# A change to a kernel

A Trainium2 kernel in Tile. Each change is traced through the code before it is run; then its result is given, and at the end why.

## The inputs

From the reference program:

~~~python
D_MODEL = 1024
BATCH = 1
SEQ = 1024
DEPTH = 1
HEAD_DIM = 64
HEADS_PER_GROUP = 8
DILATED_GROUPS = ((128, 1), (512, 4), (2048, 16))
N_GROUPS = len(DILATED_GROUPS)
N_ATTN_HEADS = N_GROUPS * HEADS_PER_GROUP
ATTN_W = N_ATTN_HEADS * HEAD_DIM
ATTN_OUT_W = HEADS_PER_GROUP * HEAD_DIM
BLOCK = 128
REL_BUCKETS = 32
REL_MAX_DISTANCE = 2048
CONV_CHANNELS = D_MODEL
CONV_WIDTH = 31
FFN_HIDDEN = -(-8 * D_MODEL // (3 * 256)) * 256
IN_W = 3 * ATTN_W + 2 * CONV_CHANNELS + 2 * D_MODEL
RMS_EPS = 1e-6
LN_EPS = 1e-5
NEG_INF = -1e30
GRID_W = 64
CTX_LEN = 256
DN_HEADS = 4
DN_HEAD_DIM = 128
DN_WIDTH = DN_HEADS * DN_HEAD_DIM
SHORT_CONV = 5
CHUNK = 64
POOL_GROUPS = 4
POOL_WINDOWS = (2, 4, 8, 16)
POOL_WIDTH = D_MODEL - DN_WIDTH
POOL_GROUP_DIM = POOL_WIDTH // POOL_GROUPS
MIX_WIDTH = DN_WIDTH + POOL_WIDTH
D_FF = 128 * ((8 * D_MODEL // 3 + 127) // 128)
FFN_CONV = 3
N_MOD = 6
NORM_EPS = 1e-6
Q_OFF = 0
K_OFF = DN_WIDTH
V_OFF = 2 * DN_WIDTH
Z_OFF = 3 * DN_WIDTH
def setup_inputs(seed=0):
    out = dict(first_inputs(seed))
    for name, value in second_inputs(seed + 1).items():
        if name != "x":
            out[name + "_2"] = value
    return out
def setup_inputs(seed=0):
    import zlib
    import numpy as np
    out = dict(_drawn_inputs(seed))
    spreads = {}
    factors = {'b_glu': 2.982,
     'b_conv_ln': 3.563,
     'ctx_2': 8.0,
     'c_ctx_2': 8.0,
     'b_mod_2': 3.167,
     'g_pre_mix_2': 5.62,
     'g_post_mix_2': 6.984,
     'g_pre_ffn_2': 4.368,
     'g_post_ffn_2': 6.555,
     'a_log_2': 5.176,
     'o_norm_2': 8.0,
     'pool_scale_2': 7.162}
    for name, (base, spread) in spreads.items():
        noise = np.random.default_rng([zlib.crc32(name.encode()), seed]).standard_normal(out[name].shape)
        drawn = base * np.exp(spread * noise) if base else spread * noise
        out[name] = jnp.asarray(drawn.astype(out[name].dtype))
    for name, factor in factors.items():
        out[name] = (out[name] * factor).astype(out[name].dtype)
    return out
~~~

## The kernel

This version passes the check below. Parts that the changes do not touch are left out, as marked.

~~~python
import math
from types import SimpleNamespace
from contextlib import ExitStack, contextmanager
import numpy as np
import concourse.bass as bass
import concourse.tile as tile
from concourse import mybir
from concourse.masks import make_identity
F32 = mybir.dt.float32
F32R = mybir.dt.float32r
AF = mybir.ActivationFunctionType
ALU = mybir.AluOpType
AX = mybir.AxisListType
PSUM = bass.MemoryType.PSUM
DRAM = bass.MemoryType.DRAM
ADD, SUB, MUL = ALU.add, ALU.subtract, ALU.mult
S = 1024
D = 1024
DIL = (1, 4, 16)
NEG = -1e30
FG = (4, 3, 3, 3, 3, 3, 3)
NYA = 6
WIDE = (0, 0, 0, 1)
BS = 16 * 128 + 16
CH = 8 * BS
NHID = 22
CTX = 256
WINDOWS = (2, 4, 8, 16)
COLS = {}
_n = 0
for _name, _w in (
    ("g_pre_mix", 8), ("b_glu", 16), ("w_dw", 248), ("b_dw", 8), ("g_conv_ln", 8), ("b_conv_ln", 8),
    ("b_conv_out", 8), ("g_post_mix", 8), ("g_pre_ffn", 8), ("g_post_ffn", 8),
    ("g_pre_mix_2", 8), ("g_post_mix_2", 8), ("g_pre_ffn_2", 8), ("g_post_ffn_2", 8),
    ("b_mod_2", 48), ("conv_qkv_2", 60), ("conv_ffn_2", 66), ("pool_scale_2", 4), ("o_norm_2", 1),
):
    COLS[_name] = (_n, _w)
    _n += _w
NCOLS = _n
class Kern:
    def __init__(self, tc, es, I, out, dbg=None):
        self.tc, self.nc, self.I, self.out, self.dbg = tc, tc.nc, I, out, dbg
        p = lambda name, bufs, **kw: es.enter_context(tc.tile_pool(name=name, bufs=bufs, **kw))
        self.const = p("const", 1)
        self.big = p("big", 54)
        self.wr = p("wr", 3)
        self.ws = p("ws", 4)
# ... lines 48 to 51 left out
        self.tags = {}
        self.bg, self.cond, self.ticking = [], [], False
    def a(self, dt=F32, name="a"):
        return self.big.tile([128, 512], dt, tag="a", name=name)
    def t(self, name="t", tag=None, bufs=4):
        if name in self.tags:
            return self.ph.tile([128, 512], F32, tag=name, name=name, bufs=self.tags[name])
        if tag is None:
            return self.tmp.tile([128, 512], F32, tag="t", name=name)
        return self.upool.tile([128, 512], F32, tag=tag, name=name, bufs=bufs)
    @contextmanager
    def phase(self, **tags):
        old = getattr(self, "ph", None), self.tags
        with self.tc.tile_pool(name="ph", bufs=1) as self.ph:
            self.tags = tags
            yield
        self.ph, self.tags = old
    def sm(self, n, name="sm"):
        return self.small.tile([128, n], F32, tag=f"sm{n}", name=name)
    def px(self, name="px", tag="x"):
        return self.psx.tile([128, 512], F32, tag=tag, name=name)
    @contextmanager
    def banks(self, **tags):
        with self.tc.tile_pool(name="psx", bufs=1, space=PSUM) as pool:
            self.psx = SimpleNamespace(tile=lambda shape, dt, tag, name: pool.tile(shape, dt, tag=tag, name=name, bufs=tags[tag]))
            yield
    def pm(self, name="pm"):
        return self.psm.tile([128, 512], F32, tag="m", name=name)
    def col(self, name, i):
        o = COLS[name][0] + i
        return self.cols[:, o:o + 1]
    def free(self, where):
        print("FREE", where, tile.free_sbuf_bytes_per_partition(self.tc))
    @contextmanager
    def later(self, n):
        self.tc.cur_priority += n
        yield
        self.tc.cur_priority -= n
    def tick(self):
        if self.ticking:
            return
        self.ticking = True
        for gens in (self.bg, self.cond):
            for g in list(gens):
                try:
                    next(g)
                except StopIteration:
                    gens.remove(g)
        self.ticking = False
    def flush(self, gens=None):
        gens = self.bg if gens is None else gens
        while gens:
            self.tick()
    def pin(self, ins):
        self.tc.keep_in_program_order(ins)
    def dump(self, name, ap):
        if self.dbg is not None and name in self.dbg:
            self.nc.sync.dma_start(self.dbg[name], ap)
    def wload(self, src, nk=4):
        nc = self.nc
        n = nk * 128
        raw = self.wr.tile([128, 512], F32, tag="wr", name="raw")
        hi = self.ws.tile([128, 512], F32R, tag="wh", name="whi")
        lo = self.ws.tile([128, 512], F32R, tag="wl", name="wlo")
        nc.sync.dma_start(raw[:, :n], src)
        nc.scalar.activation(hi[:, :n], raw[:, :n], AF.Copy)
        nc.gpsimd.tensor_tensor(out=lo[:, :n], in0=raw[:, :n], in1=hi[:, :n].bitcast(F32), op=SUB)
        return hi, lo
    def lin(self, src, acts, ns=(0, 1), order=None, ncol=512):
        nc = self.nc
        order = order or list(range(len(acts)))
        ps = [self.pm("lin") for _ in ns]
        for k0 in range(0, len(order), 4):
            ks = order[k0:k0 + 4]
            assert ks == list(range(ks[0], ks[0] + len(ks)))
            hi, lo = self.wload(src[:, ks[0] * 128:(ks[-1] + 1) * 128], len(ks))
            for p, n in zip(ps, ns):
                for i, k in enumerate(ks):
                    c = slice(i * 128, i * 128 + 128)
                    xh, xl = acts[k][n]
                    first, last = k0 + i == 0, k0 + i == len(order) - 1
                    nc.tensor.matmul(p[:, :ncol], hi[:, c], xh, start=first, stop=False)
                    nc.tensor.matmul(p[:, :ncol], lo[:, c], xh, start=False, stop=False)
                    nc.tensor.matmul(p[:, :ncol], hi[:, c], xl, start=False, stop=last)
                self.tick()
        return ps
    def split(self, src, eng=None):
        nc = self.nc
        hi, lo = self.a(F32R, "hi"), self.a(F32R, "lo")
        nc.scalar.activation(hi, src, AF.Copy)
        (eng or nc.vector).tensor_tensor(out=lo, in0=src, in1=hi.bitcast(F32), op=SUB)
        return hi, lo
    def addsq(self, acc, src, first):
        nc = self.nc
        if first:
            nc.scalar.activation(acc, src, AF.Square)
        else:
            sq = self.t("sq")
            nc.scalar.activation(sq, src, AF.Square)
            nc.vector.tensor_tensor(out=acc, in0=acc, in1=sq, op=ADD)
    def rstd_steps(self, acc, eps, ncol=512):
        nc = self.nc
        nb = ncol // 128
        ps = self.px("ss")
        for b in range(nb):
            mm = nc.tensor.matmul(ps[:, b:b + 1], acc[:, b * 128:(b + 1) * 128], self.ones[:, 0:1], start=True, stop=True)
            if b == 0:
                self.pin(mm)
        v, r = self.sm(4, "v"), self.sm(4, "r")
        nc.vector.tensor_scalar(out=v[:, :nb], in0=ps[:, :nb], scalar1=1.0 / D, scalar2=eps, op0=MUL, op1=ADD)
        nc.gpsimd.tensor_tensor(out=r[:, :nb], in0=v[:, :nb], in1=self.mhalf[:, :nb], op=ALU.pow)
        yield
        rb = self.px("rb")
        for b in range(nb):
            mm = nc.tensor.matmul(rb[:, b * 128:(b + 1) * 128], r[:, b:b + 1].to_broadcast([128, 128]), self.ident,
                                  start=True, stop=True)
            if b == 0:
                self.pin(mm)
        return rb
    def rstd(self, acc, eps):
        return self.drain(self.rstd_steps(acc, eps))
    def setup(self):
        nc, c = self.nc, self.const
        self.cols = c.tile([128, NCOLS], F32, name="cols")
        nc.sync.dma_start(self.cols, self.I["cols"])
        self.ident = c.tile([128, 128], F32, name="ident")
        make_identity(nc, self.ident)
        self.ones = c.tile([128, 128], F32, name="ones")
        nc.vector.memset(self.ones, 1.0)
        self.mean = c.tile([128, 128], F32, name="mean")
        nc.vector.memset(self.mean, 1.0 / D)
        self.mhalf = c.tile([128, 16], F32, name="mhalf")
        nc.vector.memset(self.mhalf, -0.5)
        self.hb = c.tile([128, 16], F32, name="hb")
        o = COLS["b_glu"][0]
        nc.vector.tensor_scalar(out=self.hb, in0=self.cols[:, o:o + 16], scalar1=0.5, scalar2=None, op0=MUL)
        self.mod, self.modc = c.tile([128, 48], F32, name="mod"), c.tile([128, 16], F32, name="modc")
        self.gs1, self.gsc, self.gs2, self.gp1, self.gp2 = (c.tile([128, 8], F32, name=n) for n in ("gs1", "gsc", "gs2", "gp1", "gp2"))
        self.hon = c.tile([128, 1], F32, name="hon")
        nc.vector.tensor_scalar(out=self.hon, in0=self.col("o_norm_2", 0), scalar1=0.5, scalar2=None, op0=MUL)
        self.hln = c.tile([128, 8], F32, name="hln")
        o = COLS["b_conv_ln"][0]
        nc.vector.tensor_scalar(out=self.hln, in0=self.cols[:, o:o + 8], scalar1=0.5, scalar2=None, op0=MUL)
    def bias_vectors(self):
        nc = self.nc
        tab = self.small.tile([32, 24], F32, tag="tab", name="tab")
        nc.sync.dma_start(tab, self.I["rel_bias_table"])
        self.vec = []
        for g in range(3):
            oh = self.t("oh", "s")[:32, :384]
            nc.sync.dma_start(oh, self.I["onehot"][g])
            mk = self.t("mk", "bias")[:8, :384]
            nc.sync.dma_start(mk, self.I["maskvec"][g])
            ps = self.px("bv")
            nc.tensor.matmul(ps[:8, :384], tab[:, 8 * g:8 * g + 8], oh, start=True, stop=True)
            sb = mk
            nc.vector.tensor_tensor(out=sb, in0=ps[:8, :384], in1=mk, op=ADD)
            d = self.dram.tile([8, 128, 384], F32, name=f"vec{g}")
            with self.later(300 + 400 * g):
                nc.sync.dma_start(d, sb[:, None, :].to_broadcast([8, 128, 384]))
            self.vec.append(d)
    def load_in(self):
        nc, I = self.nc, self.I
        self.xn = xn = []
        for n in range(2):
            xn.append([self.a(name="x") for _ in range(8)])
            for k in range(8):
                nc.sync.dma_start(xn[n][k], I["xT"][k, :, n * 512:(n + 1) * 512])
# ... lines 220 to 232 left out
    def glu(self, i):
        nc, I = self.nc, self.I
        up = self.upool.tile([128, 1056], F32, tag="up", name="up")
# ... lines 236 to 246 left out
        with self.later(6000):
            cv = self.upool.tile([128, 1024], F32, tag="cv", name="cv", bufs=1)
# ... lines 249 to 262 left out
    def order(self, g, ps, n, tiles):
        if g == 0:
            return [(ps, tiles[n])]
        dil = DIL[g]
        m = 512 // dil
        v = ps.rearrange("p (m c) -> p c m", c=dil)
        hc = dil // 2
        return [(v[:, ct * hc:(ct + 1) * hc, :],
                 tiles[ct].rearrange("p (c b m) -> p c b m", c=hc, b=2)[:, :, n, :]) for ct in range(2)]
    def proj(self, g, mtile, scale):
        nc = self.nc
        tiles = [self.a(name="qk0"), self.a(name="qk1")]
        for n, p in enumerate(self.lin(self.I["w_in"][mtile], self.h)):
            for s, d in self.order(g, p, n, tiles):
                nc.scalar.activation(d, s, AF.Copy, scale=scale)
        return tiles
# ... lines 279 to 319 left out
    def attn_block(self, g, hh, b, keys, q, k, v, bias):
# ... lines 321 to 324 left out
        st = self.ost.tile([128, 4, 66], F32, tag="st", name="st")
# ... lines 326 to 370 left out
    def zgate(self, m0, m, zd):
        nc = self.nc
        for n, p in enumerate(self.lin(self.I["w_in"][m0 + m], self.h)):
            t = self.t("z")
            nc.scalar.activation(t, p, AF.Tanh, scale=0.5)
            nc.sync.dma_start(zd[m, n], t)
# ... lines 377 to 402 left out
    def merge_heads(self):
        nc = self.nc
        self.oT = [[(self.a(F32R, "oh"), self.a(F32R, "ol")) for _ in range(2)] for _ in range(4)]
        for t in range(8):
            O = self.ost.tile([128, 3, 8, 66], F32, tag="O", name="O", bufs=2)
            for g in range(3):
                nc.sync.dma_start(O[:, g].rearrange("p h d -> p (h d)"), self.od[g][t * 128:(t + 1) * 128, :])
            M, L, E = (self.small.tile([128, 3, 8], F32, tag=f"mg{x}", name="mg") for x in range(3))
# ... lines 411 to 442 left out
    def mixer_out(self):
        nc, I = self.nc, self.I
        p1 = [[None, None] for _ in range(8)]
        for m in range(8):
            for n, p in enumerate(self.lin(I["w_attn_out"][m], self.oT)):
                th = self.t("za")
                nc.sync.dma_start(th, self.zad[m, n])
                p1[m][n] = self.yp.tile([128, 512], F32, tag="y", name="p1")
# ... lines 451 to 457 left out
        mg = [[None, None] for _ in range(8)]
# ... lines 459 to 502 left out
    def ffn(self, h, win, wout, hidden, gpost, xsrc, xdst, finish, background=None):
        nc, I = self.nc, self.I
# ... lines 505 to 507 left out
        for gi, gn in enumerate(FG):
# ... lines 509 to 518 left out
            for n in range(2) if last else (None,):
                acc = self.a(name="acc") if last else None
                hd = next(hid)
                for m in range(8):
                    ns = (0, 1) if n is None else (n,)
                    for nn, p in zip(ns, self.lin(I[wout][m, :, i0 * 128:(i0 + gn) * 128], hd, ns)):
                        if gi == 0:
                            ys[m][nn] = self.a(name="y") if 2 * m + nn < NYA else self.yp.tile([128, 512], F32, tag="y", name="y")
# ... lines 527 to 557 left out
    def block1(self):
        nc, I, tc = self.nc, self.I, self.tc
        dt = lambda name, shape: self.dram.tile(shape, F32, name=name)
        self.s0d = dt("s0d", [4, 2, 128, 128])
        self.x1d, self.x2d = dt("x1d", [8, 2, 128, 512]), dt("x2d", [8, 2, 128, 512])
        with ExitStack() as es:
            es.enter_context(self.banks(x=4))
            es.enter_context(self.phase(mo=1, mo2=1))
            self.upool = es.enter_context(tc.tile_pool(name="upool", bufs=2))
            self.ost = es.enter_context(tc.tile_pool(name="ost", bufs=2))
            cs = es.enter_context(tc.tile_pool(name="cs", bufs=1))
            self.csum = [cs.tile([128, 512], F32, name=f"csum{n}") for n in range(2)]
# ... lines 570 to 593 left out
        half = lambda d: (lambda k, n: d[k, n])
        h2, fin = self.norm_to(lambda k: self.col("g_pre_ffn", k))
        with ExitStack() as es:
            es.enter_context(self.banks(x=4))
            es.enter_context(self.phase(acc2=2, xr=4, sq=2))
            self.yp = es.enter_context(tc.tile_pool(name="yp", bufs=16))
# ... lines 600 to 603 left out
        with ExitStack() as es:
            es.enter_context(self.banks(x=3, g=1))
            self.yp = es.enter_context(tc.tile_pool(name="yp", bufs=16 - NYA))
# ... lines 607 to 609 left out
    def norm_to(self, gain, shift=None):
        nc = self.nc
        h = [[None, None] for _ in range(8)]
        def fin(xs, n, rb):
            for k in range(8):
                x = xs[k]
                nc.vector.scalar_tensor_tensor(out=x, in0=x, scalar=gain(k), in1=rb, op0=MUL, op1=MUL)
                if shift is None:
                    h[k][n] = self.split(x)
                else:
                    h[k][n] = self.split_add(x, shift(k))
        return h, fin
    def split_add(self, x, shift, n=512):
        nc = self.nc
        hi, lo = self.a(F32R, "hi"), self.a(F32R, "lo")
        nc.scalar.activation(hi[:, :n], x[:, :n], AF.Identity, bias=shift, scale=1.0)
        nc.vector.scalar_tensor_tensor(out=lo[:, :n], in0=x[:, :n], scalar=shift, in1=hi[:, :n].bitcast(F32), op0=ADD, op1=SUB)
        return hi, lo
    def condition(self):
        with self.tc.tile_pool(name="cp", bufs=1) as self.cp:
            yield from self.modulation()
        with self.tc.tile_pool(name="dpc", bufs=1) as self.dp:
            yield from self.context()
    def modulation(self):
        nc, I = self.nc, self.I
        cc = []
        for i in range(2):
            t = self.cp.tile([128, 1024], F32, name=f"c{i}")
            src = I["cc"]
            nc.sync.dma_start(t, bass.AP(tensor=src.tensor, offset=src.offset + i * 1024, ap=[[0, 128], [1, 1024]]))
            th = self.cp.tile([128, 1024], F32, tag="wm", name="th", bufs=2)
# ... lines 641 to 644 left out
        for j in range(48):
            w = self.cp.tile([128, 1024], F32, tag="wm", name="wm", bufs=2)
            nc.sync.dma_start(w, I["w_mod"][j])
            for i in ((1, 0) if j < 16 else (0,)):
                dst = (self.mod, self.modc)[i]
                junk = w if i == 0 else self.cp.tile([128, 1024], F32, tag="junk", name="junk")
# ... lines 651 to 665 left out
    def pool_proj(self, n):
        nc, I = self.nc, self.I
        for gi in range(4):
            p, = self.lin(I["w_in_2"][17 + gi], self.h3, (n,))
            u = self.t("u")
            nc.scalar.activation(u, p, AF.Copy)
            nc.sync.dma_start(self.pud[gi, n], u)
    def pool_mixer(self, marks):
        nc, I, tc = self.nc, self.I, self.tc
        marks = [marks[i] for i in (5, 7, 8, 9)]
        for gi, w in enumerate(WINDOWS):
            hw, cw = w // 2, 64 + w
            p1 = self.bp.tile([128, 16, 80], F32, tag="p1", name="p1")
            p2 = self.bp.tile([128, 32, 64], F32, tag="p2", name="p2")
# ... lines 680 to 684 left out
            for n in range(2):
                u = self.bp.tile([128, 512], F32, tag="u", name="u", bufs=6)
# ... lines 687 to 704 left out
            pw = self.bp.tile([128, 128], F32, tag="pw", name="pw")
# ... lines 706 to 717 left out
    def dn_consts(self):
        nc, I, pool = self.nc, self.I, self.dp
        self.tri = [pool.tile([128, 128], F32, name=f"tri{d}") for d in range(2)]
        self.dmask = [pool.tile([128, 128], F32, name=f"dmask{d}") for d in range(2)]
        self.mmask = pool.tile([128, 4, 64], F32, name="mmask")
# ... lines 723 to 726 left out
        self.ad = pool.tile([128, 2, 8], F32, name="ad")
# ... lines 728 to 732 left out
    def dn_dram(self):
        self.ub = [self.dram.tile([16, CH], F32, name=f"ub{i}") for i in range(3)]
        self.bd = [[self.dram.tile([16, CH], F32, name=f"bd{i}{j}") for j in range(2)] for i in range(3)]
    def dn_zero(self, t):
        nc = self.nc
        z = self.t("zero")
        nc.gpsimd.memset(z, 0.0)
        for c in range(4):
            nc.sync.dma_start(t[4 * c:4 * c + 4, :16384].rearrange("u (r c) -> r u c", c=128), z.rearrange("p (u c) -> p u c", u=4))
    @staticmethod
    def diag16(t, u0, n):
        return bass.AP(tensor=t.tensor, offset=t.offset + u0 * CH, ap=[[BS, 8 * n], [128, 16], [1, 16]])
    def gates(self, *args):
        return self.drain(self.gates_steps(*args))
    def gates_steps(self, acts, nch, pool, tag):
        nc, I = self.nc, self.I
        ncol = min(nch * 128, 512)
        for n, p in enumerate(self.lin(I["w_in_2"][16], acts, range(nch * 128 // ncol), None, ncol)):
# ... lines 751 to 755 left out
            for b in range(ncol // 128):
                c = n * ncol // 128 + b
                mm = nc.tensor.transpose(ps[:, c * 16:(c + 1) * 16], gT[:16, b * 128:(b + 1) * 128], self.ident[:16, :16])
                if b == 0:
                    self.pin(mm)
        T = lambda name: pool.tile([128, nch, 8], F32, name=name + tag)
        G = pool.tile([128, nch, 16], F32, name="G" + tag)
        nc.vector.tensor_copy(G.rearrange("p c g -> p (c g)"), ps[:, :nch * 16])
        ts, tt, stt = nc.vector.tensor_scalar, nc.vector.tensor_tensor, nc.vector.scalar_tensor_tensor
        beta, x, e, s, s2, pl, g = (T(n) for n in ("beta", "gx", "ge", "gs", "gs2", "gpl", "gg"))
        nc.scalar.activation(beta, G[:, :, 0:8], AF.Exp, scale=-1.0)
        ts(out=beta, in0=beta, scalar1=1.0, scalar2=None, op0=ADD)
        nc.vector.reciprocal(beta, beta)
        tt(out=x, in0=G[:, :, 8:16], in1=self.ad[:, 1, None, :].to_broadcast([128, nch, 8]), op=ADD)
        stt(out=e, in0=x, scalar=-1.0, in1=x, op0=MUL, op1=ALU.max)
# ... lines 771 to 788 left out
        yield
        pc = self.px("gc")
        w = nch * 4
        for i, (lhs, src) in enumerate(((self.tri, g1), (self.tri, g2), ((self.ones, self.ones), g1), ((self.ones, self.ones), g2))):
            for d in range(2):
                o = (2 * i + d) * w
                mm = nc.tensor.matmul(pc[:, o:o + w], lhs[d], src[:, :, 4 * d:4 * d + 4], start=True, stop=True)
                if o == 0:
                    self.pin(mm)
        D4 = lambda name: pool.tile([128, 2, nch, 4], F32, name=name + tag)
        f = lambda t: t.rearrange("p d c h -> p (d c h)")
        c1, c2, eg, neg, kd, et, bt = (D4(n) for n in ("c1", "c2", "eg", "neg", "kd", "et", "bt"))
        nc.vector.tensor_copy(f(c1), pc[:, :2 * w])
        nc.vector.tensor_copy(f(c2), pc[:, 2 * w:4 * w])
# ... lines 803 to 811 left out
        for d in range(2):
            nc.vector.tensor_copy(bt[:, d], beta[:, :, 4 * d:4 * d + 4])
        rows = self.dram.tile([3, 2 * w, 128], F32, name=f"rows{tag}")
        yield
        pr = self.px("gr")
        rs = self.t("rs")
        for i, t in enumerate((c1, c2, bt)):
            mm = nc.tensor.transpose(pr[:2 * w, i * 128:(i + 1) * 128], f(t), self.ident)
            if i == 0:
                self.pin(mm)
        nc.scalar.activation(rs[:2 * w, :384], pr[:2 * w, :384], AF.Copy)
        for i in range(3):
            nc.sync.dma_start(rows[i], rs[:2 * w, i * 128:(i + 1) * 128])
        return dict(c1=c1, c2=c2, eg=eg, neg=neg, kd=kd, et=et, bt=bt, rows=rows, nch=nch)
    def row_bcast(self, gt, i, d, h, c0, cn, name):
        r = self.t(name)
        src = gt["rows"]
        nc = self.nc
        off = src.offset + ((i * 2 + d) * gt["nch"] + c0) * 4 * 128 + h * 128
        nc.sync.dma_start(r[:, :cn * 128].rearrange("p (c i) -> p c i", i=128),
                          bass.AP(tensor=src.tensor, offset=off, ap=[[0, 128], [512, cn], [1, 128]]))
        return r
    def qkv_proj(self, mt, acts, ntok):
        nc = self.nc
        cp = self.dp.tile([128, ntok + 4], F32, tag="cpad", name="cpad", bufs=2 if ntok > 512 else 1)
        nc.gpsimd.memset(cp[:, 0:2], 0.0)
        nc.gpsimd.memset(cp[:, 2 + ntok:4 + ntok], 0.0)
        ncol = min(ntok, 512)
        for n, p in enumerate(self.lin(self.I["w_in_2"][mt], acts, range(ntok // ncol), None, ncol)):
            nc.scalar.activation(cp[:, 2 + n * ncol:2 + (n + 1) * ncol], p[:, :ncol], AF.Copy)
        return cp
    def conv5(self, mt, cp, ntok):
        nc = self.nc
        ncol = min(ntok, 512)
        o = COLS["conv_qkv_2"][0] + 5 * mt
        out = []
        for n in range(ntok // ncol):
            y = self.a(name="yT")[:, :ncol]
            b = n * ncol
            nc.vector.tensor_scalar(out=y, in0=cp[:, b:b + ncol], scalar1=self.cols[:, o:o + 1], scalar2=None, op0=MUL)
            for j in range(1, 5):
                nc.vector.scalar_tensor_tensor(out=y, in0=cp[:, b + j:b + j + ncol], scalar=self.cols[:, o + j:o + j + 1],
                                               in1=y, op0=MUL, op1=ADD)
            th = self.t("th2")[:, :ncol]
# ... lines 856 to 859 left out
    def to_tok(self, y, w):
        ps = self.px("tt")
        for b in range(w // 128):
            mm = self.nc.tensor.transpose(ps[:, b * 128:(b + 1) * 128], y[:, b * 128:(b + 1) * 128], self.ident)
            if b == 0:
                self.pin(mm)
        return ps
    def l2(self, y, w, scale):
# ... lines 868 to 883 left out
        fT = self.a(name="fT")
        nc.scalar.activation(fT[:, :w], p2[:, :w], AF.Copy)
        return tok, fT
    def qkv_rest(self, key, h, cp, ntok, R):
# ... lines 888 to 890 left out
        for y in self.conv5("qkv".index(key) * 4 + h, cp, ntok):
            yield
            if key == "v":
                ps = self.to_tok(y, w)
                v = self.a(name="vt")
                nc.scalar.activation(v[:, :w], ps[:, :w], AF.Copy, scale=0.5)
                R["vt"].append(v)
            else:
                tok, fT = yield from self.l2(y, w, 1.0 if key == "k" else 128.0 ** -0.5)
                if key == "k":
                    R["kt"].append(tok)
                R[key + "T"].append(fT)
    def dn_scores(self, h, R, gt, with_q, ub):
        nc = self.nc
        nch = gt["nch"]
        cg = min(nch, 4)
        ng = nch // cg
        w = cg * 128
        V = lambda t: t[:, :w].rearrange("p (c i) -> p c i", i=128)
        T4 = lambda tag, bufs: self.dp.tile([128, w], F32, tag=tag, name=tag, bufs=bufs)
        U = {}
        for g in range(ng):
            kT = R["kT"][g]
            kk = self.px("kk")
            for c in range(cg):
                cs = slice(c * 128, (c + 1) * 128)
                mm = nc.tensor.matmul(kk[:, cs], kT[:, cs], kT[:, cs], start=True, stop=True)
                if c == 0:
                    self.pin(mm)
            if with_q:
                kq = self.px("kq")
                for c in range(cg):
                    cs = slice(c * 128, (c + 1) * 128)
                    nc.tensor.matmul(kq[:, cs], kT[:, cs], R["qT"][g][:, cs], start=True, stop=True)
            for d in range(2):
                E = self.row_bcast(gt, 0, d, h, g * cg, cg, "E")
                F = self.row_bcast(gt, 1, d, h, g * cg, cg, "F")
                for c in range(cg):
                    cs = slice(c * 128, (c + 1) * 128)
                    nc.vector.scalar_tensor_tensor(out=E[:, cs], in0=E[:, cs], scalar=gt["c1"][:, d, g * cg + c, h:h + 1],
                                                   in1=self.dmask[d], op0=SUB, op1=ADD)
                    nc.vector.scalar_tensor_tensor(out=E[:, cs], in0=F[:, cs], scalar=gt["c2"][:, d, g * cg + c, h:h + 1],
                                                   in1=E[:, cs], op0=SUB, op1=ADD)
                nc.scalar.activation(E[:, :w], E[:, :w], AF.Exp)
                u = T4("U", 6 if ng > 1 else 2)
                nc.vector.tensor_tensor(out=u, in0=kk[:, :w], in1=E[:, :w], op=MUL)
                U[d, g] = u
                u0 = d * nch + g * cg
                nc.sync.dma_start(ub[u0:u0 + cg, :16384].rearrange("u (j i) -> j u i", i=128), V(u))
                if with_q:
                    a = T4("A", 2)
                    nc.vector.tensor_tensor(out=a, in0=kq[:, :w], in1=E[:, :w], op=MUL)
                    nc.sync.dma_start(self.dnd["A"][h, d, g], a)
                yield
        return U
    def dn_inverse(self, h, U, gt, with_q, ub, bd, wide=False):
        nc = self.nc
        nch = gt["nch"]
        cg = min(nch, 4)
        ng = nch // cg
        w = cg * 128
        V = lambda t: t[:, :w].rearrange("p (c i) -> p c i", i=128)
        T4 = lambda tag, bufs: self.dp.tile([128, w], F32, tag=tag, name=tag, bufs=bufs)
        X, T = {}, {}
        yield
        sy, Y, N0 = (self.dp.tile([128, 16, 16], F32, tag=n, name=n, bufs=1) for n in ("sy", "Y", "N0"))
        tm = self.dp.tile([128, 15, 15], F32, tag="tm", name="tm", bufs=1)
        m = 8 * nch
        if nch == 8:
            parts, dmas = [slice(0, 128)], [(slice(0, 128), 0, 16)]
        else:
            parts = [slice(64 * d, 64 * d + m) for d in range(2)]
            dmas = [(parts[d], d * nch, nch) for d in range(2)]
        be = self.dp.tile([128, 16], F32, tag="be", name="be", bufs=2)
        rows = gt["rows"]
        for p, u0, n in dmas:
            nc.sync.dma_start(sy[p], self.diag16(ub, u0, n))
            nc.sync.dma_start(be[p], bass.AP(tensor=rows.tensor, offset=rows.offset + (4 * nch + u0) * 512 + h * 128,
                                             ap=[[512, n], [16, 8], [1, 16]]))
# ... lines 970 to 981 left out
                nc.vector.tensor_reduce(out=Y[p, i, 0:i], in_=tm[p, 0:i, 0:i], op=ADD, axis=AX.X)
        for p in parts:
            nc.vector.tensor_copy(sy[p], Y[p].rearrange("p r c -> p c r"))
        for i, (f, b) in enumerate(((Y, sy), (sy, Y))):
            for d, src in ((0, f), (1, b)):
                nc.sync.dma_start(self.diag16(bd[i], d * nch, nch), src[64 * d:64 * d + m])
        units = [(d, g) for g in range(ng) for d in range(2)]
        for d, g in units:
            T[d, g], X[d, g] = T4("T", 2 * ng), T4("X", 2 * ng)
            u0 = d * nch + g * cg
            for t, src in ((T[d, g], bd[0]), (X[d, g], bd[1])):
                nc.sync.dma_start(V(t), src[u0:u0 + cg, :16384].rearrange("u (j i) -> j u i", i=128))
        for _ in range(4):
            yield
        for lv in range(3):
            for us in [units] if wide else (units[:2], units[2:])[:ng]:
                its = [self.dn_merge(lv, d, cg, U[d, g], T[d, g], X[d, g], wide and g, lambda c, d=d, g=g: gt["bt"][:, d, g * cg + c, h:h + 1])
                       for d, g in us]
                for _ in range(3 if lv < 2 else 2):
                    for it in its:
                        next(it)
                    yield
        for d, g in units:
            bt = gt["bt"][:, d, g * cg:(g + 1) * cg, h]
            nc.gpsimd.tensor_tensor(out=V(X[d, g]), in0=V(X[d, g]), in1=bt[:, :, None].to_broadcast([128, cg, 128]), op=MUL)
            if with_q:
                nc.sync.dma_start(self.dnd["X"][h, d, g], X[d, g])
        return X
    def dn_merge(self, lv, d, cg, U, T, X, extra, beta):
        nc = self.nc
        w = cg * 128
        bank = self.pm("mg") if extra else self.px("mg", "g") if cg == 4 or d == 0 else self.px("mg")
        G = self.dp.tile([128, w], F32, tag="G", name="G", bufs=2)
        def mm(c, *args):
            x = nc.tensor.matmul(*args, start=True, stop=True)
            if c == 0:
                self.pin(x)
        if lv == 2:
            a, b = (slice(0, 64), slice(64, 128))[::1 - 2 * d]
            at = lambda c, s: slice(c * 128 + s.start, c * 128 + s.stop)
            for c in range(cg):
                mm(c, bank[b, c * 64:c * 64 + 64], U[a, at(c, b)], T[a, at(c, a)])
            for c in range(cg):
                nc.vector.tensor_scalar(out=G[b, c * 64:c * 64 + 64], in0=bank[b, c * 64:c * 64 + 64], scalar1=beta(c)[b],
                                        scalar2=-1.0, op0=MUL, op1=MUL)
            yield
            for c in range(cg):
                mm(c, bank[a, 256 + c * 64:320 + c * 64], G[b, c * 64:c * 64 + 64], X[b, at(c, b)])
            nc.scalar.activation(X[a, :].rearrange("p (c i) -> p c i", i=128)[:, :, b],
                                 bank[a, 256:256 + cg * 64].rearrange("p (c i) -> p c i", i=64), AF.Copy)
            yield
            return
        bs = (16, 32)[lv]
        nq = 64 // bs
        cols = lambda t, odd: t.rearrange("p (q two b) -> p q two b", two=2, b=bs)[:, :, odd, :]
        one = lambda t, c, odd: cols(t[:, c * 128:(c + 1) * 128], odd)
        sel, oth = d, 1 - d
        half = lambda i: bank[:, i * 256:i * 256 + cg * 64].rearrange("p (q b) -> p q b", b=bs)
        for c in range(cg):
            mm(c, half(0)[:, c * nq:(c + 1) * nq], U[:, c * 128:(c + 1) * 128], one(T, c, sel))
        nc.gpsimd.memset(G, 0.0)
        mk = self.mmask[:, 2 * d + lv, :].rearrange("p (q b) -> p q b", b=bs)
        for c in range(cg):
            nc.vector.scalar_tensor_tensor(out=one(G, c, sel), in0=half(0)[:, c * nq:(c + 1) * nq], scalar=beta(c), in1=mk, op0=MUL, op1=MUL)
        yield
        for c in range(cg):
            mm(c, half(1)[:, c * nq:(c + 1) * nq], G[:, c * 128:(c + 1) * 128], one(X, c, oth))
        nc.vector.tensor_tensor(out=cols(X, oth), in0=cols(X, oth), in1=half(1), op=ADD)
        yield
        for c in range(cg):
            x = nc.tensor.transpose(bank[:, c * 128:(c + 1) * 128], X[:, c * 128:(c + 1) * 128], self.ident)
            if c == 0:
                self.pin(x)
        nc.scalar.activation(T[:, :w], bank[:, :w], AF.Copy)
        yield
    def dn_scan(self, h, d, R, gt, X, A, S, out):
        nc = self.nc
        nch = gt["nch"]
        cg = min(nch, 4)
        Q = lambda tag, bufs=4 if out is not None else 2: self.dp.tile([128, 128], F32, tag=tag, name=tag, bufs=bufs)
        for c in (range(nch) if d == 0 else range(nch - 1, -1, -1)):
            g, cs = c // cg, slice((c % cg) * 128, (c % cg) * 128 + 128)
            col = lambda n: gt[n][:, d, c, h:h + 1]
            kdt = Q("kdt")
            nc.scalar.activation(kdt, R["kt"][g][:, cs], AF.Copy, scale=col("kd"))
            pa = self.pm("pa")
            if S is None:
                r = R["vt"][g][:, cs]
            else:
                r = Q("r")
                nc.tensor.matmul(pa[:, 0:128], R["kT"][g][:, cs], S, start=True, stop=True)
                nc.vector.scalar_tensor_tensor(out=r, in0=pa[:, 0:128], scalar=col("neg"), in1=R["vt"][g][:, cs], op0=MUL, op1=ADD)
            nc.tensor.matmul(pa[:, 128:256], X[d, g][:, cs], r, start=True, stop=True)
            vn = Q("vn")
            act = nc.scalar.activation(vn, pa[:, 128:256], AF.Copy)
            nc.tensor.matmul(pa[:, 256:384], kdt, vn, start=True, stop=True)
            Sn = Q("S", 16 if out is not None else 3)
            if S is None:
                nc.vector.tensor_copy(Sn, pa[:, 256:384])
            else:
                nc.vector.scalar_tensor_tensor(out=Sn, in0=S, scalar=col("et"), in1=pa[:, 256:384], op0=MUL, op1=ADD)
            if out is not None:
                ot, seen = out
                o = ot[g][:, cs]
                po = self.px("pod")
                nc.tensor.matmul(po[:, 0:128], R["qT"][g][:, cs], S, start=True, stop=True)
                pe = nc.tensor.matmul(po[:, 128:256], A[d, g][:, cs], vn, start=True, stop=True)
                if c in seen:
                    nc.vector.scalar_tensor_tensor(out=o, in0=po[:, 0:128], scalar=col("eg"), in1=o, op0=MUL, op1=ADD)
                else:
                    nc.scalar.activation(o, po[:, 0:128], AF.Copy, scale=col("eg"))
                    seen.add(c)
                nc.vector.tensor_tensor(out=o, in0=o, in1=po[:, 128:256], op=ADD)
                self.last = pe.ins, act.ins
            S = Sn
            yield S
    def scan_both(self, h, R, gt, X, A, S0, out):
        its = [self.dn_scan(h, d, R, gt, X, A, S0[d], out) for d in range(2)]
        S = [None, None]
        for _ in range(gt["nch"]):
            for d in range(2):
                S[d] = next(its[d])
            yield
        return S
    def context(self):
        nc, I = self.nc, self.I
        self.dn_consts()
        acc = self.t("acc")
        def load(k):
            x = self.dp.tile([128, CTX], F32, tag="cx", name="cx", bufs=3)
            nc.sync.dma_start(x, I["ctxT"][k])
            return x
# ... lines 1114 to 1121 left out
        yield
        rb = yield from self.rstd_steps(acc, 1e-6, CTX)
        hc = []
        for k in range(8):
            x = load(k)
            nc.vector.scalar_tensor_tensor(out=x, in0=x, scalar=self.gsc[:, k:k + 1], in1=rb[:, :CTX], op0=MUL, op1=MUL)
            hi, lo = (self.dp.tile([128, CTX], F32R, name=f"hc{k}{i}") for i in range(2))
# ... lines 1129 to 1131 left out
            if k % 2:
                yield
        gt = yield from self.gates_steps(hc, 2, self.dp, "c")
        for h in range(4):
            R = dict(kt=[], kT=[], vt=[], qT=[])
            for key in "kv":
                cp = self.qkv_proj("qkv".index(key) * 4 + h, hc, CTX)
                yield from self.qkv_rest(key, h, cp, CTX, R)
            U = yield from self.dn_scores(h, R, gt, False, self.ub[0])
            X = yield from self.dn_inverse(h, U, gt, False, self.ub[0], self.bd[0])
            S = yield from self.scan_both(h, R, gt, X, None, [None, None], None)
# ... lines 1143 to 1145 left out
    def drain(g):
        while True:
            try:
                next(g)
            except StopIteration as e:
                return e.value
    def delta_head(self, h, cp, R):
        nc = self.nc
        yield from self.qkv_rest("q", h, cp, S, R)
        assert len(R["kT"]) == len(R["vt"]) == 2
        for key in ("kt", "kT", "vt", "qT"):
            for g in range(2):
                nc.sync.dma_start(self.dnd[key][h, g], R[key][g])
        U = yield from self.dn_scores(h, R, self.gtx, True, self.ub[1 + h % 2])
        while self.inverted < h:
            yield
        yield from self.dn_inverse(h, U, self.gtx, True, self.ub[1 + h % 2], self.bd[1 + h % 2], WIDE[h])
        self.inverted += 1
    def delta(self):
        self.inverted = 0
        for h in range(4):
            R = dict(kt=[], kT=[], vt=[], qT=[])
            for key in "kvq":
                cp = self.qkv_proj("qkv".index(key) * 4 + h, self.h3, S)
                self.bg.append(self.delta_head(h, cp, R) if key == "q" else self.qkv_rest(key, h, cp, S, R))
        self.pool_proj(1)
        for h in range(4):
            self.z_proj(h, (0, 1) if h else (1,))
        self.flush()
    def z_proj(self, h, ns):
        nc = self.nc
        for n, p in zip(ns, self.lin(self.I["w_in_2"][12 + h], self.h3, ns)):
            th = self.t("z")
            nc.scalar.activation(th, p, AF.Tanh, scale=0.5)
            nc.vector.scalar_tensor_tensor(out=th, in0=th, scalar=1.0, in1=p, op0=ADD, op1=MUL)
            nc.sync.dma_start(self.szd[h, n], th)
    def states(self):
        nc = self.nc
        sc, ots = [], []
        def load(src):
            t = self.a(name="dn")
            nc.sync.dma_start(t, src)
            return t
        for h in range(4):
            S0 = []
            for d in range(2):
                S0.append(self.dp.tile([128, 128], F32, tag="S", name="S0", bufs=16))
                nc.sync.dma_start(S0[d], self.s0d[h, d])
            R = {key: [load(self.dnd[key][h, g]) for g in range(2)] for key in ("kT", "vt", "kt", "qT")}
            X, A = {}, {}
            for d, g in ((0, 0), (1, 1)):
                X[d, g], A[d, g] = load(self.dnd["X"][h, d, g]), load(self.dnd["A"][h, d, g])
            ot = [self.dp.tile([128, 512], F32, tag="o", name="o", bufs=8) for _ in range(2)]
            ots.append(ot)
            sc.append((h, R, X, A, S0, ot))
        its = []
        for h, R, X, A, S0, ot in sc:
            for d, g in ((0, 1), (1, 0)):
                X[d, g], A[d, g] = load(self.dnd["X"][h, d, g]), load(self.dnd["A"][h, d, g])
            its.append(self.scan_both(h, R, self.gtx, X, A, S0, (ot, set())))
        marks = []
        for i in range(10):
            for j, it in enumerate(its):
                if j == 3 and i > 1 or j < 3 and i < 8:
                    next(it)
            marks.append(self.last)
        self.pool_mixer(marks)
# ... lines 1213 to 1238 left out
    def convglu(self, idx, w, h, first, last):
# ... lines 1240 to 1242 left out
        if first:
            for i in idx:
                gps[i] = self.gate_pad(w[i], h, (0,))
            for i in idx:
                p, = self.lin(w[NHID + i], h, (0,))
                ups[i] = self.a(name="up")
                nc.scalar.activation(ups[i], p, AF.Copy)
            self.flush()
        for i in idx:
# ... lines 1252 to 1254 left out
            for n in range(2):
                b = n * 512
                s = self.t("sg")
                nc.vector.tensor_scalar(out=s, in0=gp[:, b:b + 512], scalar1=self.cols[:, o:o + 1], scalar2=None, op0=MUL)
                for j in range(1, 3):
                    nc.vector.scalar_tensor_tensor(out=s, in0=gp[:, b + j:b + j + 512], scalar=self.cols[:, o + j:o + j + 1],
                                                   in1=s, op0=MUL, op1=ADD)
                th = self.t("th")
# ... lines 1263 to 1269 left out
        for _ in range(1 + last):
            yield [r[i] for i in idx]
    def gate_pad(self, w, h, ns, gp=None):
        nc = self.nc
        if gp is None:
            gp = self.fp.tile([128, 1028], F32, tag="gp", name="gp")
            nc.gpsimd.memset(gp[:, 0:1], 0.0)
            nc.gpsimd.memset(gp[:, 1025:1026], 0.0)
        for n, pg in zip(ns, self.lin(w, h, ns)):
            nc.scalar.activation(gp[:, 1 + n * 512:1 + (n + 1) * 512], pg, AF.Copy)
        return gp
    def block2(self):
        nc, I, tc = self.nc, self.I, self.tc
        dt = lambda name, shape: self.dram.tile(shape, F32, name=name)
        self.x3d = dt("x3d", [8, 2, 128, 512])
        self.pod, self.szd = (dt(n, [4, 2, 128, 512]) for n in ("pod", "szd"))
        half = lambda d: (lambda k, n: d[k, n])
        self.pud = dt("pud", [4, 2, 128, 512])
        self.dnd = {key: dt("dnd" + key, [4, 2, 128, 512]) for key in ("kt", "kT", "vt", "qT")}
        for key in ("X", "A"):
            self.dnd[key] = dt("dnd" + key, [4, 2, 2, 128, 512])
        with ExitStack() as es0:
            self.gp = es0.enter_context(tc.tile_pool(name="gp", bufs=1))
            with ExitStack() as es:
                es.enter_context(self.banks(x=2, g=2))
                with self.phase(acc2=1, xr=4, sq=2):
                    self.pool_proj(0)
# ... lines 1297 to 1299 left out
                self.dp = es.enter_context(tc.tile_pool(name="dp", bufs=1))
                self.dn_consts()
                self.gtx = self.gates(self.h3, 8, self.gp, "x")
                self.delta()
                self.free("delta")
            es = ExitStack()
            es.enter_context(self.banks(x=4))
            self.dp = es.enter_context(tc.tile_pool(name="dps", bufs=1))
            self.bp = es.enter_context(tc.tile_pool(name="bp", bufs=1))
            self.inv = self.bp.tile([128, 4, 80], F32, name="inv")
# ... lines 1310 to 1315 left out
        with ExitStack() as es:
            es.enter_context(self.banks(x=4))
            es.enter_context(self.phase(acc2=2, xr=4, sq=2))
            self.yp = es.enter_context(tc.tile_pool(name="yp", bufs=16 - NYA))
            self.fp = es.enter_context(tc.tile_pool(name="fp", bufs=4))
            h4, fin = self.norm_to(lambda k: self.gs2[:, k:k + 1], lambda k: self.mod[:, 24 + k:25 + k])
            self.dense_out("w_out_2", acts, lambda k: self.gp1[:, k:k + 1], half(self.x2d), half(self.x3d), fin,
                           [4, 5, 6, 7, 0, 1, 2, 3])
            self.free("ffn2")
            self.ffn(h4, "w_up_2", "w_down_2", self.convglu, lambda k: self.gp2[:, k:k + 1], half(self.x3d),
                     (lambda k, n: self.out[k, :, n * 512:(n + 1) * 512]), None)
            self.flush()
def body(tc, nc, I, out, dbg=None):
    with ExitStack() as es:
        K = Kern(tc, es, I, out, dbg)
        K.setup()
        K.block1()
        K.block2()
def _bucket(dist):
    d = np.maximum(dist, 0)
    df = np.maximum(d, 1).astype(np.float32)
    large = 16 + (np.log(df / np.float32(16)) / np.float32(math.log(2048 / 16)) * np.float32(16)).astype(np.int32)
    return np.where(d < 16, d, np.minimum(large, 31))
def _wt(w):
    k, m = w.shape
    return np.ascontiguousarray(w.reshape(k // 128, 128, m // 128, 128).transpose(2, 1, 0, 3).reshape(m // 128, 128, k))
def _vec(v):
    v = v.reshape(-1, v.shape[-1])
    return v.reshape(v.shape[0], -1, 128).transpose(2, 1, 0).reshape(128, -1)
def layout(inputs):
    X = {k: np.asarray(v) for k, v in inputs.items()}
    A = {}
    A["xT"] = np.ascontiguousarray(X["x"][0].T).reshape(8, 128, 1024)
    for n in ("w_in", "w_conv_out", "w_attn_out", "w_mix_out", "w_ffn_in", "w_ffn_out"):
        A[n] = _wt(X[n][0])
    A["cols"] = np.ascontiguousarray(np.concatenate([_vec(X[n][0]) for n in COLS], axis=1))
    A["rel_bias_table"] = X["rel_bias_table"]
    oh = np.zeros((3, 32, 384), np.float32)
# ... lines 1354 to 1374 left out
    mm = np.zeros((128, 4, 64), np.float32)
    for d in range(2):
        for lv, bs in enumerate((16, 32)):
# ... lines 1378 to 1391 left out
def kernel(**inputs):
# ... lines 1393 to 1396 left out
    I = {k: nc.dram_tensor("in_" + k, v.shape, mybir.dt.from_np(v.dtype), kind="ExternalInput").ap()
         for k, v in arrays.items()}
    out = nc.dram_tensor("out_x", (8, 128, 1024), F32, kind="ExternalOutput").ap()
# ... lines 1400 to 1405 left out
~~~

## The check

Each version is built for the chip and then run in the instruction-level simulator with its race detector on. The run must end, and the outputs must be finite and agree with the reference within bounds. A version can fail by a data race, a semaphore race, a deadlock, NaN or inf, wrong values, a read of memory that it has not written, or a refusal by the build. The simulator fills memory that was never written with NaN and refuses most reads of bytes that still belong to an earlier tile. Tile gives a tile its slot at its first write; tiles of one tag take their slots in the order in which the code first writes them, while other ready work may be reordered; a deadlock over slots is found when the kernel is built.

## Change 1, to the kernel above

~~~diff
--- before.py
+++ after.py
@@ -20,7 +20,6 @@
 NEG = -1e30
 FG = (4, 3, 3, 3, 3, 3, 3)
 NYA = 6
-WIDE = (0, 0, 0, 1)
 BS = 16 * 128 + 16
 CH = 8 * BS
 NHID = 22
@@ -943,7 +942,7 @@
                     nc.sync.dma_start(self.dnd["A"][h, d, g], a)
                 yield
         return U
-    def dn_inverse(self, h, U, gt, with_q, ub, bd, wide=False):
+    def dn_inverse(self, h, U, gt, with_q, ub, bd):
         nc = self.nc
         nch = gt["nch"]
         cg = min(nch, 4)
@@ -994,24 +993,22 @@
         for _ in range(4):
             yield
         for lv in range(3):
-            for us in [units] if wide else (units[:2], units[2:])[:ng]:
-                its = [self.dn_merge(lv, d, cg, U[d, g], T[d, g], X[d, g], wide and g, lambda c, d=d, g=g: gt["bt"][:, d, g * cg + c, h:h + 1])
-                       for d, g in us]
-                for _ in range(3 if lv < 2 else 2):
-                    for it in its:
-                        next(it)
-                    yield
+            banks = [self.px("mg", "g") for _ in range(ng)]
+            its = [self.dn_merge(lv, d, cg, U[d, g], T[d, g], X[d, g], banks[g][:, d * 256:d * 256 + 256],
+                                 lambda c, d=d, g=g: gt["bt"][:, d, g * cg + c, h:h + 1]) for d, g in units]
+            for _ in range(3 if lv < 2 else 2):
+                for it in its:
+                    next(it)
+                yield
         for d, g in units:
             bt = gt["bt"][:, d, g * cg:(g + 1) * cg, h]
             nc.gpsimd.tensor_tensor(out=V(X[d, g]), in0=V(X[d, g]), in1=bt[:, :, None].to_broadcast([128, cg, 128]), op=MUL)
             if with_q:
                 nc.sync.dma_start(self.dnd["X"][h, d, g], X[d, g])
         return X
-    def dn_merge(self, lv, d, cg, U, T, X, extra, beta):
+    def dn_merge(self, lv, d, cg, U, T, X, bank, beta):
         nc = self.nc
         w = cg * 128
-        bank = self.pm("mg") if extra else self.px("mg", "g") if cg == 4 or d == 0 else self.px("mg")
-        G = self.dp.tile([128, w], F32, tag="G", name="G", bufs=2)
         def mm(c, *args):
             x = nc.tensor.matmul(*args, start=True, stop=True)
             if c == 0:
@@ -1022,37 +1019,39 @@
             for c in range(cg):
                 mm(c, bank[b, c * 64:c * 64 + 64], U[a, at(c, b)], T[a, at(c, a)])
             for c in range(cg):
-                nc.vector.tensor_scalar(out=G[b, c * 64:c * 64 + 64], in0=bank[b, c * 64:c * 64 + 64], scalar1=beta(c)[b],
+                nc.vector.tensor_scalar(out=U[b, at(c, a)], in0=bank[b, c * 64:c * 64 + 64], scalar1=beta(c)[b],
                                         scalar2=-1.0, op0=MUL, op1=MUL)
             yield
             for c in range(cg):
-                mm(c, bank[a, 256 + c * 64:320 + c * 64], G[b, c * 64:c * 64 + 64], X[b, at(c, b)])
+                mm(c, bank[a, c * 64:c * 64 + 64], U[b, at(c, a)], X[b, at(c, b)])
             nc.scalar.activation(X[a, :].rearrange("p (c i) -> p c i", i=128)[:, :, b],
-                                 bank[a, 256:256 + cg * 64].rearrange("p (c i) -> p c i", i=64), AF.Copy)
+                                 bank[a, :cg * 64].rearrange("p (c i) -> p c i", i=64), AF.Copy)
             yield
             return
+        G = self.dp.tile([128, w], F32, tag="G", name="G", bufs=2)
         bs = (16, 32)[lv]
         nq = 64 // bs
         cols = lambda t, odd: t.rearrange("p (q two b) -> p q two b", two=2, b=bs)[:, :, odd, :]
         one = lambda t, c, odd: cols(t[:, c * 128:(c + 1) * 128], odd)
         sel, oth = d, 1 - d
-        half = lambda i: bank[:, i * 256:i * 256 + cg * 64].rearrange("p (q b) -> p q b", b=bs)
+        out = bank[:, :cg * 64].rearrange("p (q b) -> p q b", b=bs)
         for c in range(cg):
-            mm(c, half(0)[:, c * nq:(c + 1) * nq], U[:, c * 128:(c + 1) * 128], one(T, c, sel))
+            mm(c, out[:, c * nq:(c + 1) * nq], U[:, c * 128:(c + 1) * 128], one(T, c, sel))
         nc.gpsimd.memset(G, 0.0)
         mk = self.mmask[:, 2 * d + lv, :].rearrange("p (q b) -> p q b", b=bs)
         for c in range(cg):
-            nc.vector.scalar_tensor_tensor(out=one(G, c, sel), in0=half(0)[:, c * nq:(c + 1) * nq], scalar=beta(c), in1=mk, op0=MUL, op1=MUL)
+            nc.vector.scalar_tensor_tensor(out=one(G, c, sel), in0=out[:, c * nq:(c + 1) * nq], scalar=beta(c), in1=mk, op0=MUL, op1=MUL)
         yield
         for c in range(cg):
-            mm(c, half(1)[:, c * nq:(c + 1) * nq], G[:, c * 128:(c + 1) * 128], one(X, c, oth))
-        nc.vector.tensor_tensor(out=cols(X, oth), in0=cols(X, oth), in1=half(1), op=ADD)
+            mm(c, out[:, c * nq:(c + 1) * nq], G[:, c * 128:(c + 1) * 128], one(X, c, oth))
+        nc.vector.tensor_tensor(out=cols(X, oth), in0=cols(X, oth), in1=out, op=ADD)
         yield
+        tp = self.px("mt")
         for c in range(cg):
-            x = nc.tensor.transpose(bank[:, c * 128:(c + 1) * 128], X[:, c * 128:(c + 1) * 128], self.ident)
+            x = nc.tensor.transpose(tp[:, c * 128:(c + 1) * 128], X[:, c * 128:(c + 1) * 128], self.ident)
             if c == 0:
                 self.pin(x)
-        nc.scalar.activation(T[:, :w], bank[:, :w], AF.Copy)
+        nc.scalar.activation(T[:, :w], tp[:, :w], AF.Copy)
         yield
     def dn_scan(self, h, d, R, gt, X, A, S, out):
         nc = self.nc
@@ -1159,7 +1158,7 @@
         U = yield from self.dn_scores(h, R, self.gtx, True, self.ub[1 + h % 2])
         while self.inverted < h:
             yield
-        yield from self.dn_inverse(h, U, self.gtx, True, self.ub[1 + h % 2], self.bd[1 + h % 2], WIDE[h])
+        yield from self.dn_inverse(h, U, self.gtx, True, self.ub[1 + h % 2], self.bd[1 + h % 2])
         self.inverted += 1
     def delta(self):
         self.inverted = 0
~~~

### Trace

1. The diff in order.
 - `WIDE` and the `wide` parameter go; head 3 loses its variant.
 - `dn_inverse` takes `ng` tiles `px("mg","g")` per level. All units run in one batch, and each unit gets columns `d*256:d*256+256` of bank `g`.
 - `dn_merge` takes `bank`. The `pm`/`px` choice goes, and `G` is made only at levels 0 and 1.
 - Level 2 puts its product in `U[b, at(c, a)]` instead of `G`, and the second product in `bank[a, c*64...]`.
 - Levels 0 and 1 use one `out` of `cg*64` columns for both products. The transpose moves to a new tile `tp = self.px("mt")`, of tag `x`.
 - The `delta_head` call drops `WIDE[h]`.

2. Shapes. With nch=8, cg=4, ng=2, `out` is 256 columns: 1 KiB, half a bank. d=0 has columns 0-255 and d=1 has 256-511. In the context nch=2, cg=2, ng=1, so 128 columns are used out of each 256. All slices fit one 2 KiB bank. `tp` is a full bank of 512 columns.

3. Do the two directions spoil each other's sums in the shared bank? Each matmul has `start=True, stop=True`, so nothing is accumulated across instructions. The Trainium skill's PSUM page says `first_mm` clears bits and not data, so d=1's start leaves d=0's finished values in place. Reuse of `out` by the second product follows the vector reads of the first through `G`, which is its operand. This closes.

4. Level 2 row tiles. For d=0, `U[a,...]` has rows 0-63 and writes partitions 64-127. For d=1 it has rows 64-127 and writes partitions 0-63 of the same bank, next in the PE stream. These are two row tiles in one bank, which the PSUM page warns of; its measured error is for one bank × quadrant. Here the quadrants differ. In the second product d=0 uses rows 64-127 onto partitions 0-63, so a given quadrant always meets the same row tile. A bank conflict is not shown by the measurement.

5. Is `U[b, at(c, a)]` free to overwrite? Levels 0 and 1 read all of `U` and come first. Level 2 reads `U[a, at(c, b)]`, another quarter. The store `nc.sync.dma_start(ub[...], V(u))` reads it earlier and is a tracked dependency. Output, input and `beta(c)[b]` lie on the same partitions `b`. The product then reads `U[b, ...]` and `X[b, ...]` with a common start partition. Values are those that `G` held. This closes.

6. Tag `x` in `block2`: `self.banks(x=2, g=2)`. Before, with cg=4, `dn_merge` used `g` (or `pm`) and never `x`. Now every level-0 and level-1 unit needs an `x` slot. Who holds the two `x` slots meanwhile? In `dn_scores` with `with_q`, `kk` and `kq` take both. They are read by `out=u, in0=kk...` and `out=a, in0=kq...` for d=0 and d=1, so neither is released until both `u` tiles of that `g` are written.

7. `u` comes from `T4("U", 6 if ng > 1 else 2)`: six slots. Head 0 takes four. Head 1's g=0 takes numbers five and six. Head 1's g=1, d=0 is the seventh and needs head 0's first `U` released. That tile's last accessor is head 0's level 2.

8. Does the code write head 1's g=1 scores before head 0's transposes? `lin` ticks once per four k tiles. `self.h3` is taken as eight tiles (D=1024), so there are two ticks per projection and six per head. Thus head 1's generator is appended six ticks after head 0's. Let `qkv_rest` for q yield n times; n is the same for both heads, though lines inside are left out. Head 0 then steps as follows:
 - steps n+1 to n+4: scores;
 - step n+5: the first `yield` of `dn_inverse`;
 - steps n+6 to n+9: `for _ in range(4)`, later if the left-out lines 970-981 also yield;
 - step n+10: level 0 first product; n+11: second; n+12: the `mt` transposes.

9. Head 1 on head 0's count: scores at n+7 (g=0, d=0), n+8 (g=0, d=1), n+9 (g=1, d=0, with new `kk` and `kq` written there), n+10 (g=1, d=1). So `kk` and `kq` for g=1 are written in code order at n+9, before `mt` at n+12. Any hidden yields in lines 970-981 only push `mt` further back. `while self.inverted < h` stands after `dn_scores`, so it does not hold head 1's scores back.

10. Can the scheduler let `mt` go first? Tiles of one tag are first written in the order in which the code writes them, so `mt` follows head 1's g=1 `kk` and `kq` in tag `x`. With two slots, `mt` needs at least one of that pair released. The chain is:
 - `mt` (head 0, level 0) waits for `kk` or `kq` (head 1, g=1) to be released;
 - both wait for head 1's g=1 products; the write of `u` from `kk` waits for a seventh `U` slot, and `a` for d=1 follows in tag order for its own tile, while `kq` also needs its d=1 read;
 - the `U` slot waits for head 0's level 2;
 - level 2 waits for `T`, rewritten at levels 0 and 1 by `activation(T[:, :w], tp[:, :w], ...)` from `mt`.
 That is a cycle.

11. Step 10 leans on `kq` too: might `kq` be released without `U`? Its readers write tag `A` with two slots, freed by DMA, and need only `E`. So `kq`'s slot may in principle come free while `kk` stays stuck. The next claimants of `x` in code order would then go through that one slot: other heads' `to_tok` and `l2` tiles, then `mt`. But the d=1 `E` at n+10 and its `A` do not need `U`, so a slot could indeed circulate. Does any claimant before `mt` need two slots at once, or the stuck one? Head 0's four level-0 `mt` tiles each need only one. So the cycle is certain only where one more tile of the pair kind is pinned, or where reading order holds `a` behind `u`.

12. What orders `a` behind `u`? For d=1 the code writes `u` (the eighth `U`) and then `a`, both on VectorE from the same `E`. If the scheduler moves `a` ahead of the blocked `u`, `kq` is released; if VectorE keeps its order, it is not. `kk` stays held either way. The freed slot must also carry `l2` tiles of head 2, traced between; how many `l2` keeps live is in left-out lines 868-883, so one slot may not be enough. The context's use (ng=1, one head at a time) has no such overlap.

13. Weighing: names, operand starts, shapes and values hold. The shared-bank row tiles are a lesser risk, since their quadrants differ. The leading fault is the new claim on tag `x` inside the merge, with `kk` held by a `U` slot that only the merge frees. It would be met at build. The forecast is a slot deadlock, with an escape only through a `kq` slot released early.

Verdict before the run: it deadlocks (chance of passing: 24 in 100).

### Result

The version passed the check.

## Why change 1 passed

A near version deadlocked:

~~~text
DeadlockException: Deadlock detected!
Tile G_21036 (needed by I-21041, InstTensorScalarPtr from kernel.py::1023) is waiting for a slot of tag 'G' (without tag= or offset=, a tile's tag is its name) of pool 'dp' (bufs=2); all of that tag's slots are held by G_21018, G_21027.
Tile whi_22785 (needed by I-22788, InstActivation from kernel.py::116) is waiting for a slot of tag 'wh' of pool 'ws' (bufs=4); all of that tag's slots are held by whi_22703, whi_22721, whi_22743, whi_22761.
Tile raw_22844 (needed by I-22847, InstDMACopy from kernel.py::115) is waiting for a slot of tag 'wr' of pool 'wr' (bufs=3); all of that tag's slots are held by raw_22784, raw_22802, raw_22826.
[cut]
~~~

From that version to this one:

~~~diff
--- before.py
+++ after.py
@@ -1010,5 +1010,4 @@
         nc = self.nc
         w = cg * 128
-        G = self.dp.tile([128, w], F32, tag="G", name="G", bufs=2)
         def mm(c, *args):
             x = nc.tensor.matmul(*args, start=True, stop=True)
@@ -1021,13 +1020,14 @@
                 mm(c, bank[b, c * 64:c * 64 + 64], U[a, at(c, b)], T[a, at(c, a)])
             for c in range(cg):
-                nc.vector.tensor_scalar(out=G[b, c * 64:c * 64 + 64], in0=bank[b, c * 64:c * 64 + 64], scalar1=beta(c)[b],
+                nc.vector.tensor_scalar(out=U[b, at(c, a)], in0=bank[b, c * 64:c * 64 + 64], scalar1=beta(c)[b],
                                         scalar2=-1.0, op0=MUL, op1=MUL)
             yield
             for c in range(cg):
-                mm(c, bank[a, c * 64:c * 64 + 64], G[b, c * 64:c * 64 + 64], X[b, at(c, b)])
+                mm(c, bank[a, c * 64:c * 64 + 64], U[b, at(c, a)], X[b, at(c, b)])
             nc.scalar.activation(X[a, :].rearrange("p (c i) -> p c i", i=128)[:, :, b],
                                  bank[a, :cg * 64].rearrange("p (c i) -> p c i", i=64), AF.Copy)
             yield
             return
+        G = self.dp.tile([128, w], F32, tag="G", name="G", bufs=2)
         bs = (16, 32)[lv]
         nq = 64 // bs
~~~

The easiest place to break is tag `G`, with `bufs=2`, now that `for d, g in units` takes four units through each step together. In the near version level 2 writes a `G` per unit before the `yield` and reads it only after. `G_21036`, the third unit's tile, waits for `G_21018` and `G_21027`, which are freed only by second-step matmuls traced after all four first steps. The blocked instruction is an `InstTensorScalarPtr` at line 1023, the level-2 `tensor_scalar` that scales the first product into `G`. How the ring closes is not in the part shown; likely through the pinned PE order.

This version writes `out=U[b, at(c, a)]`, so level 2 claims no slot of tag `G`. Those bytes are dead: levels 0 and 1 have read all of `U`, and level 2 reads `U[a, at(c, b)]`. Four units still share two `G` slots at levels 0 and 1, and the run shows that this resolves.

The rule, from the message: a first write waits while every slot of its tag is held. In the kernel before the change `units[:2], units[2:]` kept two units per batch, and only the `wide` head ran four; that passed too, so four tiles on two slots are a wait and not by themselves a ring.

The trace in hindsight. Step 8 went wrong: "`lin` ticks once per four k tiles". `self.tick()` stands inside `for p, n in zip(ps, ns)`, so a projection over two halves ticks four times and a head twelve, not six. On the trace's own counts head 1 then writes its g=1 `kk` at n+15, not n+9. Head 0's `mt` tiles come at n+12 and n+15, and its generator is earlier in `bg`, so they precede that `kk`. Step 9's counts fall with it, and the order that step 10 needs is left without support unless the left-out lines 970-981 yield. Step 6 also erred on `kq`: its readers write `a`, so its release does not wait for the `u` tiles. Step 11 had already shown that step 10's cycle was not closed, yet step 13 kept it as the leading fault.

No step counted the four `G` tiles on two slots, although step 1 noted the single batch.

On step 4: level 2 puts two row tiles into one bank, but VectorE or ScalarE reads each product out of that tile before the next direction's matmuls, and Tile serializes a same-bank pair of two engines within a tile. The Trainium skill's PSUM page quotes a vendor rule against that at the same time, while its measured error is per bank × quadrant. The simulator pass does not settle it for the chip.

To carry over. When a change runs more generators in lockstep, count for each pool tag the tiles written before a `yield` and read after it against `bufs`. Place interleaved generators by the exact loop level at which the tick stands.
